# A change to a kernel

A Trainium2 kernel in Tile. Each change is traced through the code before it is run; then its result is given, and at the end why.

## The inputs

From the reference program:

~~~python
D_MODEL = 1024
BATCH = 1
SEQ = 2048
DEPTH = 2
GRID_W = 64
CTX_LEN = 256
EPS = 1e-6
N_DIR = 2
CONV_K = 3
SSD_HEADS = 6
SSD_HEAD_DIM = 64
SSD_GROUPS = 2
SSD_HPG = SSD_HEADS // SSD_GROUPS
SSD_STATE = 64
SSD_CHUNK = 128
SSD_WIDTH = SSD_HEADS * SSD_HEAD_DIM
GDN_HEADS = 4
GDN_HEAD_DIM = 64
GDN_CHUNK = 64
GDN_WIDTH = GDN_HEADS * GDN_HEAD_DIM
ATTN_Q_HEADS = 6
ATTN_KV_HEADS = 2
ATTN_GROUP = ATTN_Q_HEADS // ATTN_KV_HEADS
ATTN_HEAD_DIM = 64
ATTN_WIDTH = ATTN_Q_HEADS * ATTN_HEAD_DIM
ATTN_KV_WIDTH = ATTN_KV_HEADS * ATTN_HEAD_DIM
ATTN_BLOCK = 128
ROPE_THETA = 10000.0
D_MIX = SSD_WIDTH + GDN_WIDTH + ATTN_WIDTH
CONV_SPLITS = (SSD_WIDTH, SSD_GROUPS * SSD_STATE, SSD_GROUPS * SSD_STATE, GDN_WIDTH, GDN_WIDTH, GDN_WIDTH)
CONV_DIM = sum(CONV_SPLITS)
PROJ_SPLITS = (CONV_DIM, SSD_WIDTH, N_DIR * SSD_HEADS, GDN_WIDTH, N_DIR * GDN_HEADS, N_DIR * GDN_HEADS,
               ATTN_WIDTH, ATTN_KV_WIDTH, ATTN_KV_WIDTH, ATTN_WIDTH)
def setup_inputs(seed: int = 0) -> dict:
    key = jax.random.key(seed)
    ks = jax.random.split(key, 24)
    f32 = jnp.float32
    def nrm(k, shape, s):
        return jax.random.normal(k, shape, f32) * s
    def dt_bias_init(k, shape):
        dt = jnp.exp(jax.random.uniform(k, shape, f32, math.log(1e-3), math.log(1e-1)))
        return dt + jnp.log(-jnp.expm1(-dt))
    return {
        'x': nrm(ks[0], (BATCH, SEQ, D_MODEL), 1.0),
        'c': nrm(ks[1], (BATCH, D_MODEL), 1.0),
        'ctx': nrm(ks[2], (BATCH, CTX_LEN, D_MODEL), 1.0),
        'c_ctx': nrm(ks[3], (D_MODEL,), 1.0),
        'norm_w': 1.0 + nrm(ks[4], (DEPTH, D_MODEL), 0.02),
        'w_mod': nrm(ks[5], (DEPTH, D_MODEL, 3 * D_MODEL), D_MODEL ** -0.5),
        'b_mod': nrm(ks[6], (DEPTH, 3 * D_MODEL), 0.01),
        'w_in': nrm(ks[7], (DEPTH, D_MODEL, PROJ_DIM), D_MODEL ** -0.5),
        'conv_w': nrm(ks[8], (DEPTH, CONV_K, CONV_DIM), CONV_K ** -0.5),
        'conv_b': nrm(ks[9], (DEPTH, CONV_DIM), 0.01),
        'ssd_A_log': jnp.log(jax.random.uniform(ks[10], (DEPTH, N_DIR, SSD_HEADS), f32, 1.0, 16.0)),
        'ssd_dt_bias': dt_bias_init(ks[11], (DEPTH, N_DIR, SSD_HEADS)),
        'ssd_D': 1.0 + nrm(ks[12], (DEPTH, SSD_HEADS), 0.1),
        'ssd_norm_w': 1.0 + nrm(ks[13], (DEPTH, SSD_WIDTH), 0.02),
        'gdn_A_log': jnp.log(jax.random.uniform(ks[14], (DEPTH, N_DIR, GDN_HEADS), f32, 1.0, 16.0)),
        'gdn_dt_bias': dt_bias_init(ks[15], (DEPTH, N_DIR, GDN_HEADS)),
        'gdn_norm_w': 1.0 + nrm(ks[16], (DEPTH, GDN_HEAD_DIM), 0.02),
        'q_norm_w': 1.0 + nrm(ks[17], (DEPTH, ATTN_HEAD_DIM), 0.02),
        'k_norm_w': 1.0 + nrm(ks[18], (DEPTH, ATTN_HEAD_DIM), 0.02),
        'w_out': nrm(ks[19], (DEPTH, D_MIX, D_MODEL), D_MIX ** -0.5),
    }
def setup_inputs(seed=0):
    import zlib
    import numpy as np
    out = dict(_drawn_inputs(seed))
    spreads = {}
    factors = {'ctx': 3.143,
     'norm_w': 3.513,
     'b_mod': 3.564,
     'conv_b': 8.0,
     'ssd_D': 22.448,
     'ssd_norm_w': 14.906,
     'gdn_norm_w': 8.0,
     'q_norm_w': 8.0,
     'k_norm_w': 8.0}
    for name, (base, spread) in spreads.items():
        noise = np.random.default_rng([zlib.crc32(name.encode()), seed]).standard_normal(out[name].shape)
        drawn = base * np.exp(spread * noise) if base else spread * noise
        out[name] = jnp.asarray(drawn.astype(out[name].dtype))
    for name, factor in factors.items():
        out[name] = (out[name] * factor).astype(out[name].dtype)
    return out
~~~

## The kernel

This version passes the check below. Parts that the changes do not touch are left out, as marked.

~~~python
from contextlib import ExitStack
import numpy as np
import concourse.bass as bass
import concourse.tile as tile
from concourse import mybir
from concourse._compat import with_exitstack
F32 = mybir.dt.float32
F32R = mybir.dt.float32r
AF = mybir.ActivationFunctionType
ALU = mybir.AluOpType
AX = mybir.AxisListType
PSUM = bass.MemoryType.PSUM
DRAM = bass.MemoryType.DRAM
P = 128
D = 1024
KD = D // P
LC, LX = 256, 2048
NTOK = LC + LX
NT = NTOK // P
TC = LC // P
DEPTH = 2
EPS = 1e-6
CONV = 1408
NM = CONV // P
PROJ = 3100
NAT0 = CONV
QKV0 = 2076
AZ0 = 2716
# ... lines 29 to 34 stand in the diff
    k = np.arange(P)
    kk, ii = k[:, None], k[None, :]
    same = (kk // 64) == (ii // 64)
    loc = np.arange(64)[None, :]
    kl = kk % 64
    parts = dict(
        ident=np.eye(P),
        suf=kk > ii, sub=kk < ii, lef=kk <= ii, geb=kk >= ii,
        guf=(kk > ii) & same, gub=(kk < ii) & same, glef=(kk <= ii) & same, ggeb=(kk >= ii) & same,
        cle=kl <= loc, cge=kl >= loc, clt=kl < loc, cgt=kl > loc,
        ones=np.ones((P, P)),
        par=(kk // 64) == np.arange(2)[None, :],
        two=(kk % 2) == np.arange(2)[None, :],
    )
    off, arrs, o = {}, [], 0
    for n, a in parts.items():
# ... lines 51 to 53 left out
        arrs.append(a)
# ... lines 55 to 68 left out
def hybrid_kernel(ctx, tc, x, c, ctx_in, c_ctx, norm_w, w_mod, b_mod, w_in, conv_w, conv_b, ssd_A_log,
# ... lines 70 to 72 left out
    const = ctx.enter_context(tc.tile_pool(reuse_waits="tile", name="const", bufs=1))
    lay = ctx.enter_context(tc.tile_pool(reuse_waits="tile", name="lay", bufs=2))
    dram = ctx.enter_context(tc.tile_pool(name="dram", bufs=1, space=DRAM))
# ... lines 76 to 79 left out
    def cc(n):
        o, w = C_OFF[n]
        return cst[:, o:o + w]
    ident = cc("ident")
# ... lines 84 to 90 left out
    with tc.tile_pool(reuse_waits="tile", name="ini", bufs=1) as ini:
        th = ini.tile([P, 2, KD], F32, name="th")
        nc.scalar.activation(out=th, in_=cl, func=AF.Tanh, scale=0.5)
        nc.vector.scalar_tensor_tensor(out=th, in0=th, scalar=1.0, in1=cl, op0=ALU.add, op1=ALU.mult)
        nc.vector.tensor_scalar(out=th, in0=th, scalar1=0.5, scalar2=None, op0=ALU.mult)
        nc.vector.tensor_copy(sch[:, :, 0:2].rearrange("p k j -> p j k"), th)
        nc.vector.tensor_tensor(out=sch[:, :, 2:4].rearrange("p k j -> p j k"), in0=th,
                                in1=sch[:, :, 0:2].bitcast(F32).rearrange("p k j -> p j k"), op=ALU.subtract)
# ... lines 99 to 102 left out
    qt_d = dram.tile([P, HQ, NTOK], F32, name="qt_d")
# ... lines 104 to 111 left out
    sr_d = dram.tile([HQ * NTOK], F32, name="sr_d")
    sm_d = dram.tile([HQ * NTOK], F32, name="sm_d")
    xn_d = dram.tile([NT, P, 384], F32, name="xn_d")
    mx_d = dram.tile([D, NTOK], F32, name="mx_d")
# ... lines 116 to 121 left out
    def constants():
        nc.sync.dma_start(cst, cst_in)
        nc.gpsimd.tensor_copy(identr, ident)
        for n in maskr:
            nc.gpsimd.tensor_copy(maskr[n], cc(n))
# ... lines 127 to 132 left out
    def layer_vectors(l, L, ps=None):
        lv = L[0]
        with ExitStack() as vx:
            vp = vx.enter_context(tc.tile_pool(reuse_waits="tile", name="vec", bufs=1))
            if ps is None:
                pool = vx.enter_context(tc.tile_pool(reuse_waits="tile", name="vps0", bufs=1, space=PSUM, side="right"))
# ... lines 139 to 147 left out
            pt = ps("ptv")
            nc.tensor.transpose(pt[:, 0:80], rows, ident[:80, :80])
            nc.vector.tensor_copy(lv, pt[:, 0:80])
            nc.vector.tensor_scalar(out=lv[:, 32:76], in0=lv[:, 32:76], scalar1=0.5, scalar2=None, op0=ALU.mult)
            nc.vector.tensor_scalar(out=lv[:, 79:80], in0=lv[:, 79:80], scalar1=0.5, scalar2=None, op0=ALU.mult)
    def layer_rows(l, L):
# ... lines 154 to 159 left out
        for a, src in enumerate((q_norm_w, k_norm_w)):
            nc.sync.dma_start(qkw[:, a, :], src[l:l + 1, :].to_broadcast([P, 64]))
    def modulation(l, L, ps=None, parts=(0, 1), hook=None, wmp=None):
# ... lines 163 to 165 left out
        early = ps is None
        with ExitStack() as vx:
            if ps is None:
                pool = vx.enter_context(tc.tile_pool(reuse_waits="tile", name="vps1", bufs=1, space=PSUM, side="right"))
                ps = lambda name: pool.tile([P, 512], F32, name=name, bufs=2 if name == "pmv" else 1)
            if early:
                wmp = vx.enter_context(tc.tile_pool(reuse_waits="tile", name="wm", bufs=6, side="right"))
            for nb in (0, 2, 1, 3, 4, 5):
                if (0 if nb < 4 else 1) not in parts:
                    continue
                ns = slice(nb * 512, nb * 512 + 512)
                pm = ps("pmv")[0:4, :]
                kn = 2
                for kh in range(KD // kn):
                    if hook and nb == 0 and kh == 3:
                        hook()
                    ks = slice(kn * kh, kn * kh + kn)
                    wt = wmp.tile([P, kn, 512], F32, name="wmt")
                    nc.sync.dma_start(wt, wm[:, ks, ns])
                    wh = wmp.tile([P, kn, 512], F32R, name="wmh")
                    nc.scalar.copy(out=wh, in_=wt)
                    wl = wmp.tile([P, kn, 512], F32R, name="wml")
                    eng = nc.gpsimd if kh % 2 == 1 else nc.vector
                    eng.tensor_tensor(out=wl, in0=wt, in1=wh.bitcast(F32), op=ALU.subtract)
                    for k in range(kn):
                        for i, w in enumerate((wh, wl)):
# ... lines 192 to 195 left out
                two = cc("two")[0:4, :]
                if nb < 4:
                    pt = ps("pmt")[:, 0:8]
                    for j in range(4):
                        nc.tensor.matmul(pt[:, 2 * j:2 * j + 2], mr[:, j * P:(j + 1) * P], two, start=True, stop=True)
                    mt = mod[nb % 2][:, 4 * (nb // 2):4 * (nb // 2) + 4, :]
                    nc.vector.tensor_tensor(out=mt, in0=pt.rearrange("p (j c) -> p j c", c=2),
                                            in1=lv[:, 4 * nb:4 * nb + 4, None].to_broadcast([P, 4, 2]), op=ALU.add)
                    if nb >= 2:
                        nc.vector.scalar_tensor_tensor(out=mt, in0=mt, scalar=1.0,
                                                       in1=lv[:, 16 + 4 * nb:20 + 4 * nb, None].to_broadcast([P, 4, 2]), op0=ALU.add, op1=ALU.mult)
                else:
                    pt = ps("pmt")[0:2, :]
# ... lines 209 to 214 left out
    for l in range(DEPTH):
# ... lines 216 to 226 left out
        kv = kvx.enter_context(tc.tile_pool(reuse_waits="tile", name="kv", bufs=1, side="right" if l % 2 else "left"))
        khh = kv.tile([P, HK, NTOK], F32R, name="khh")
        klo = kv.tile([65, HK, NTOK], F32R, name="klo")
        v1 = kv.tile([P, NT, 129], F32, name="v1")
        gates = lay.tile([P, NT, 28], F32, name="gates", bufs=1)
        with ExitStack() as ax:
            xp = ax.enter_context(tc.tile_pool(reuse_waits="tile", name="xp", bufs=2))
            npool = ax.enter_context(tc.tile_pool(reuse_waits="tile", name="np", bufs=2))
            hp = ax.enter_context(tc.tile_pool(reuse_waits="tile", name="hp", bufs=1))
            wtp = ax.enter_context(tc.tile_pool(reuse_waits="tile", name="wtp", bufs=2))
            wp = ax.enter_context(tc.tile_pool(reuse_waits="tile", name="wp", bufs=2))
            cp = ax.enter_context(tc.tile_pool(reuse_waits="tile", name="cp", bufs=2))
            ptr = ax.enter_context(tc.tile_pool(reuse_waits="tile", name="ptr", bufs=3, space=PSUM))
            pmm = ax.enter_context(tc.tile_pool(reuse_waits="tile", name="pmm", bufs=5, space=PSUM))
# ... lines 241 to 248 left out
            def qk_tile(t, ps, h0, nh):
# ... lines 250 to 277 left out
                nq = min(nh, HQ - h0)
                hl = npool.tile([P, 5, 2, 64], F32R, name="hl")
                nc.scalar.copy(out=hl[:, :nq, 0, :], in_=xq[:, :nq, :])
                nc.vector.tensor_tensor(out=hl[:, :nq, 1, :], in0=xq[:, :nq, :], in1=hl[:, :nq, 0, :].bitcast(F32), op=ALU.subtract)
                if nh > nq:
                    nc.scalar.copy(out=hl[:, 1:3, :, :], in_=xq[:, 1:3, None, :].to_broadcast([P, 2, 2, 64]))
                    nc.vector.tensor_tensor(out=hl[:, 3:5, 0, :], in0=xq[:, 1:3, :], in1=hl[:, 1:3, 0, :].bitcast(F32), op=ALU.subtract)
                    nc.vector.tensor_copy(hl[:, 3:5, 1, 0:1], cc("ones")[:, 0:2, None])
                qo = npool.tile([P, 5, P], F32R, name="qo", bufs=1)
                ts = slice(t * P, (t + 1) * P)
                for a, b in ((0, 3), (3, 5)):
                    pt = ptr.tile([P, 4, P], F32R, name="ptq", tag="pt")
                    for i in range(a, b):
                        w = 65 if nh > nq and i >= 3 else P
                        nc.tensor.transpose(pt[0:w, i - a, :], hl[:, i, :, :].rearrange("p a d -> p (a d)")[:, 0:w], identr)
                    pf = pt.bitcast(F32)
                    if nh == nq:
                        nc.scalar.copy(out=qo[:, a:b, :], in_=pf[:, 0:b - a, :])
                    elif a == 0:
                        nc.scalar.copy(out=qo[:, 0:1, :], in_=pf[:, 0:1, :])
                        nc.scalar.copy(out=khh[:, :, ts], in_=pf[:, 1:3, :])
                    else:
                        nc.scalar.copy(out=klo[:, :, ts], in_=pf[0:65, 0:2, :])
                nc.sync.dma_start(qt_d[:, h0:h0 + nq, ts], qo[:, :nq, :].bitcast(F32))
            def prep(t0, tb):
                j = 1 if t0 + tb < TC else 0
                xs = []
                for u in range(2):
# ... lines 306 to 311 left out
                    nc.vector.tensor_scalar(out=ss[:, 0:1], in0=ss[:, 0:1], scalar1=1.0 / D, scalar2=EPS,
                                            op0=ALU.mult, op1=ALU.add)
                    rsqrt(ss[:, 1:2], ss[:, 0:1], 1)
                    nc.vector.tensor_scalar(out=xt, in0=xt, scalar1=ss[:, 1:2], scalar2=None, op0=ALU.mult)
                    xs.append(xt)
                sl = slice(tb * P, tb * P + 256)
                for k2 in range(KD // 2):
                    pt = ptr.tile([P, 2, 256], F32, name="pt")
                    for kq in range(2):
                        k = 2 * k2 + kq
                        for u in range(2):
                            nc.tensor.transpose(pt[:, kq, u * P:(u + 1) * P], xs[u][:, k * P:(k + 1) * P], ident)
                    ht = xp.tile([P, 2, 256], F32, name="ht")
                    for kq in range(2):
                        k = 2 * k2 + kq
                        nc.scalar.activation(out=ht[:, kq, :], in_=pt[:, kq, :], func=AF.Identity,
                                             bias=mod[k // 4][:, k % 4, j:j + 1], scale=mod[k // 4][:, 4 + k % 4, j:j + 1])
                    ks = slice(2 * k2, 2 * k2 + 2)
                    nc.vector.tensor_copy(hi[:, ks, sl], ht)
                    nc.vector.tensor_tensor(out=lo[:, ks, sl], in0=ht, in1=hi[:, ks, sl].bitcast(F32), op=ALU.subtract)
            def load_w(c0, w):
                wh = wp.tile([P, KD, w], F32R, name="wh", tag="wh")
                wl = wp.tile([P, KD, w], F32R, name="wl", tag="wl")
                for kh in range(2):
                    ks = slice(4 * kh, 4 * kh + 4)
                    wt = wtp.tile([P, 4, w], F32, name="wt", tag="wt")
                    nc.sync.dma_start(wt, w_l[:, ks, c0:c0 + w])
                    nc.scalar.copy(out=wh[:, ks, :], in_=wt)
                    nc.vector.tensor_tensor(out=wl[:, ks, :], in0=wt, in1=wh[:, ks, :].bitcast(F32), op=ALU.subtract)
                return wh, wl
            with (tc.high_priority() if l else ExitStack()):
# ... lines 343 to 346 left out
            for g, (t0, ntl) in enumerate(GRP):
                for bi, (kind, c0, w, arg) in enumerate(blocks):
                    if g == 0 and bi == 3:
                        nc.gpsimd.tensor_copy(v1[:, :, 64:65], cc("ones")[:, None, 0:1].to_broadcast([P, NT, 1]))
                    wh, wl = load_w(c0, w) if g or bi else w_first
                    if kind == "n":
                        for u in range(ntl):
# ... lines 354 to 360 left out
                            for k in range(KD):
                                a = slice(u * P, (u + 1) * P)
# ... lines 363 to 365 left out
                            if arg < 2:
                                zw = 334 if arg == 0 else 50
                                zn = cp.tile([P, 334], F32, name="zn", tag="zn")
                                if arg == 0:
                                    nc.scalar.activation(out=zn, in_=ps, func=AF.Tanh, scale=0.5)
                                    nc.vector.scalar_tensor_tensor(out=zn, in0=zn, scalar=1.0, in1=ps, op0=ALU.add, op1=ALU.mult)
                                    nc.sync.dma_start(zn_d[t, :, 0:334], zn)
                                else:
# ... lines 374 to 380 left out
                                    for o0, s0, n0 in ((0, 0, 50), (50, 62, 256)):
                                        nc.scalar.activation(out=zn[:, o0:o0 + n0], in_=ps[:, s0:s0 + n0], func=AF.Tanh, scale=0.5)
                                        nc.vector.scalar_tensor_tensor(out=zn[:, o0:o0 + n0], in0=zn[:, o0:o0 + n0], scalar=1.0,
                                                                       in1=ps[:, s0:s0 + n0], op0=ALU.add, op1=ALU.mult)
                                    nc.sync.dma_start(zn_d[t, :, 334:640], zn[:, 0:306])
                            else:
                                if arg == 2:
                                    qk_tile(t, ps, 0, 5)
                                else:
                                    nc.vector.tensor_copy(v1[:, t, 0:64], ps[:, 192:256])
                                    nc.vector.tensor_copy(v1[:, t, 65:129], ps[:, 256:320])
# ... lines 392 to 394 left out
                    else:
                        for m in range(w // P):
                            ch = c0 // P + m
# ... lines 398 to 408 left out
                            for sb, (s0, sn) in enumerate(((0, 256), (256, 512)) if g == 0 else ((0, 384), (384, 384))):
                                if last and g == 0 and sb == 0 and (kind == "z" or ch in (4, 5, 6)):
# ... lines 411 to 420 left out
                                if kind == "z":
                                    z = cp.tile([P, 512], F32, name="z", tag="z", bufs=1)
                                    nc.scalar.activation(out=z[:, :sn], in_=ps, func=AF.Tanh, scale=0.5)
                                    nc.vector.scalar_tensor_tensor(out=z[:, :sn], in0=z[:, :sn], scalar=1.0, in1=ps,
                                                                   op0=ALU.add, op1=ALU.mult)
                                    nc.sync.dma_start(zt_d[(arg + m) * P:(arg + m + 1) * P,
                                                           t0 * P + s0:t0 * P + s0 + sn], z[:, :sn])
                                else:
                                    d0 = s0 + 2 if g else s0 + 1 + sb
                                    nc.scalar.copy(out=raw[:, d0:d0 + sn], in_=ps)
                            if kind == "t":
                                nc.gpsimd.tensor_copy(halo[:, ch, :], raw[:, 768:770])
                                n0 = GT if g < 2 else GT + 1
                                acc = cp.tile([P, GT + 1], F32, name="acc", tag="acc", bufs=1)
                                th = cp.tile([P, GT + 1], F32, name="th", bufs=1)
                                nc.vector.tensor_scalar(out=acc[:, :n0], in0=raw[:, 1:1 + n0], scalar1=lv[:, 43 + ch:44 + ch],
                                                        scalar2=lv[:, 65 + ch:66 + ch], op0=ALU.mult, op1=ALU.add)
                                nc.vector.scalar_tensor_tensor(out=acc[:, :n0], in0=raw[:, 0:n0], scalar=lv[:, 32 + ch:33 + ch],
                                                               in1=acc[:, :n0], op0=ALU.mult, op1=ALU.add)
                                nc.vector.scalar_tensor_tensor(out=acc[:, :n0], in0=raw[:, 2:2 + n0], scalar=lv[:, 54 + ch:55 + ch],
                                                               in1=acc[:, :n0], op0=ALU.mult, op1=ALU.add)
                                nc.scalar.activation(out=th[:, :n0], in_=acc[:, :n0], func=AF.Tanh)
                                nc.vector.scalar_tensor_tensor(out=th[:, :n0], in0=th[:, :n0], scalar=1.0, in1=acc[:, :n0],
                                                               op0=ALU.add, op1=ALU.mult)
                                r0 = slice(ch * P, (ch + 1) * P)
                                if g == 0:
                                    nc.sync.dma_start(cv_d[r0, 0:256], th[:, 0:256])
                                    nc.sync.dma_start(cv_d[r0, 256:767], th[:, 257:768])
                                else:
                                    b0 = t0 * P - 1
                                    nc.sync.dma_start(cv_d[r0, b0:b0 + n0], th[:, :n0])
# ... lines 452 to 459 stand in the diff
            def banks(nx, n):
                psx.close()
                psg[:] = [nx and psx.enter_context(tc.tile_pool(reuse_waits="tile", name="ps_x", bufs=nx, space=PSUM)),
                          psx.enter_context(tc.tile_pool(reuse_waits="tile", name="ps_g", bufs=n, space=PSUM)), 0]
            def slot(name):
                return psg[1].tile([P, 512], F32, name=name, tag="g")
            def aslot(name):
                psg[2] += 1
                if psg[0] and psg[2] > 60 and psg[2] % 4 == 0:
                    return psg[0].tile([P, 512], F32, name=name, tag="x")
                return ps_s.tile([P, 512], F32, name=name, tag="s")
            banks(1, 3)
            nmz = [ap_.tile([P, 4, 65], F32R, name=f"nmz{i}", bufs=1) for i in range(2)]
            for i in range(2):
                nc.gpsimd.memset(nmz[i].bitcast(F32), 0.0)
# ... lines 475 to 482 stand in the diff
                st.update(q2=q2, qm=qm)
                kn = (k1t - k0t) * P
                pieces = [(a, min(512, kn - a)) for a in range(0, kn, 512)]
                nu = qn // P
                mx = ap_.tile([P, 4, 5], F32, name="mx", bufs=2)
                for u in range(nu):
                    for i, (a, n) in enumerate(pieces):
                        pq = aslot("pq")
                        nc.tensor.matmul(pq[:, :n], q2[:, u * P:(u + 1) * P], khh[:, kvh, k0t * P + a:k0t * P + a + n],
                                         start=True, stop=True)
                        nc.vector.tensor_reduce(mx[:, u, i:i + 1], pq[:, :n], axis=AX.X, op=ALU.max)
                        yield
                nz = nmz[next(turn) % 2]
                nc.vector.tensor_reduce(nz[:, 0:nu, 64:65], mx[:, 0:nu, 0:len(pieces)], axis=AX.X, op=ALU.max, negate=True)
                for _ in range(3):
                    yield
                pm = aslot("pm")
                for u in range(nu):
# ... lines 501 to 533 stand in the diff
                    pv()
                os_ = ap_.tile([65, 512], F32, name="os_", bufs=1)
                nc.scalar.copy(out=os_[:, :qn], in_=po[0:65, :qn])
# ... lines 537 to 542 stand in the diff
            def load_wo():
                wsp = bx.enter_context(tc.tile_pool(reuse_waits="tile", name="wsp", bufs=5, side="right"))
                dpool.append(wsp)
                dw = bx.enter_context(tc.tile_pool(reuse_waits="tile", name="dw", bufs=1, side="right"))
                wo = w_out[l].rearrange("(k p) n -> p k n", p=P)
                raw = []
                for k in range(KD):
                    ws = wsp.tile([P, D], F32, name="ws", tag="ws")
                    nc.sync.dma_start(ws, wo[:, k, :])
                    raw.append(ws)
                    if k >= 5 - 1:
                        split_wo(dw, raw.pop(0))
                    yield
                while raw:
                    split_wo(dw, raw.pop(0))
            def split_wo(dw, ws):
                k = len(woh)
                woh.append(dw.tile([P, D], F32R, name=f"woh{k}"))
                wol.append(dw.tile([P, D], F32R, name=f"wol{k}"))
                nc.scalar.copy(out=woh[k], in_=ws)
                nc.vector.tensor_tensor(out=wol[k], in0=ws, in1=woh[k].bitcast(F32), op=ALU.subtract)
            def sslot(name):
                return ps_s.tile([P, 512], F32, name=name, tag="s")
            def next_layer():
                if not last:
                    Ln.append(layer_tiles())
                    layer_vectors(l + 1, Ln[0], ps=sslot)
                    yield
                    yield from modulation(l + 1, Ln[0], ps=sslot, wmp=wmp)
                    layer_rows(l + 1, Ln[0])
# ... lines 573 to 580 stand in the diff
                    sm = ap_.tile([P, 24], F32, name="sm", bufs=2)
                    fl = slice(HQ * q0, HQ * (q0 + qn))
                    nc.sync.dma_start(sm[:, :w], sm_d[fl].rearrange("(p w) -> p w", w=w))
                    nc.vector.reciprocal(sm[:, :w], sm[:, :w])
                    nc.sync.dma_start(sr_d[fl].rearrange("(p w) -> p w", w=w), sm[:, :w])
                def adv(gs, n):
                    while n and gs:
                        if next(gs[0], gs) is gs:
                            gs.pop(0)
                        else:
                            n -= 1
                side_work = load_wo()
# ... lines 593 to 622 stand in the diff
            gpx = bx.enter_context(ExitStack())
            gp = gpx.enter_context(tc.tile_pool(reuse_waits="tile", name="gp", bufs=1))
            gqx = ExitStack()
            gq = gqx.enter_context(tc.tile_pool(reuse_waits="tile", name="gq", bufs=1))
            ot0 = TC if last else 0
            sp = gq.tile([P, NT, 20], F32, name="sp")
            al = gq.tile([P, NT, 20], F32, name="al")
            alh = gq.tile([P, NT, 20], F32R, name="alh")
            all_ = gq.tile([P, NT, 20], F32R, name="all_")
            be = gq.tile([P, NT, 8], F32, name="be")
            ecum = gq.tile([P, NT, 12], F32, name="ecum")
            dtd = gq.tile([P, NT, 12], F32, name="dtd")
            etg = gq.tile([P, NT, 2, 3], F32, name="etg")
            kdc = gp.tile([P, NT, 2, 4], F32, name="kdc")
            dsc = gp.tile([P, NT, 2, 4], F32, name="dsc")
            def gating():
                with tc.tile_pool(reuse_waits="tile", name="gw", bufs=1) as gw:
                    xg = gw.tile([P, NT, 20], F32, name="xg")
                    nc.vector.tensor_tensor(out=xg, in0=gates[:, :, 0:20], in1=rowv[:, None, 0:20].to_broadcast([P, NT, 20]), op=ALU.add)
                    e = gw.tile([P, NT, 20], F32, name="e")
                    nc.scalar.activation(out=e, in_=xg, func=AF.Abs)
                    nc.scalar.activation(out=e, in_=e, func=AF.Exp, scale=-1.0)
                    u = gw.tile([P, NT, 20], F32, name="u")
                    nc.vector.tensor_scalar(out=u, in0=e, scalar1=2.0, scalar2=None, op0=ALU.add)
# ... lines 647 to 654 left out
                    for q in (15, 13, 11, 9, 7, 5, 3):
                        nc.vector.scalar_tensor_tensor(out=p_, in0=p_, scalar=1.0 / q, in1=w, op0=ALU.add, op1=ALU.mult)
                    nc.vector.scalar_tensor_tensor(out=p_, in0=p_, scalar=1.0, in1=uf, op0=ALU.add, op1=ALU.mult)
                    nc.vector.tensor_scalar(out=xf, in0=xf, scalar1=0.0, scalar2=None, op0=ALU.max)
                    nc.vector.scalar_tensor_tensor(out=sp.rearrange("p a b -> p (a b)"), in0=p_, scalar=2.0, in1=xf,
                                                   op0=ALU.mult, op1=ALU.add)
                    na = gw.tile([P, 20], F32, name="na")
                    nc.scalar.activation(out=na, in_=rowv[:, 20:40], func=AF.Exp)
                    nc.vector.tensor_scalar(out=na, in0=na, scalar1=-1.0, scalar2=None, op0=ALU.mult)
                    nc.vector.tensor_tensor(out=al, in0=sp, in1=na[:, None, :].to_broadcast([P, NT, 20]), op=ALU.mult)
                    nc.scalar.copy(out=alh, in_=al)
                    nc.vector.tensor_tensor(out=all_, in0=al, in1=alh.bitcast(F32), op=ALU.subtract)
                    nc.scalar.activation(out=be, in_=gates[:, :, 20:28], func=AF.Tanh, scale=0.5)
                    nc.vector.tensor_scalar(out=be, in0=be, scalar1=0.5, scalar2=0.5, op0=ALU.mult, op1=ALU.add)
# ... lines 669 to 673 left out
                    for d, (m, m2) in enumerate((("glef", "guf"), ("ggeb", "gub"))):
                        ds_ = slice(4 * d, 4 * d + 4)
                        nc.scalar.activation(out=eg[:, :, ds_], in_=sums(cc(m), 12 + 4 * d, 4), func=AF.Exp)
                        pk = sums(cc(m2), 12 + 4 * d, 4)
                        for c in range(2):
                            nc.scalar.activation(out=kdc[(1 - d) * 64:(2 - d) * 64, :, 1 - c if d else c, :], in_=pk[c * 64:c * 64 + 64], func=AF.Exp)
                    for src, dst in ((be, be_d), (eg, eg_d)):
                        for d in range(2):
                            bi_ = gw.tile([P, 72], F32, name="bi_", bufs=2)
                            if dst is eg_d:
# ... lines 684 to 690 left out
                            if dst is eg_d:
# ... lines 692 to 695 left out
                    for ch in range(2):
                        pv = sums(cc("par")[:, ch:ch + 1].to_broadcast([P, P]), 12, 8)
                        for d in range(2):
                            hs = slice(d * 64, d * 64 + 64)
                            nc.scalar.activation(out=dsc[hs, :, 1 - ch if d else ch, :], in_=pv[hs, :, 4 * d:4 * d + 4], func=AF.Exp)
                    for d, (m, m2, o) in enumerate((("lef", "suf", 0), ("geb", "sub", 6))):
                        nc.scalar.activation(out=ecum[:, :, o:o + 6], in_=sums(cc(m), o, 6), func=AF.Exp)
                        nc.scalar.activation(out=dtd[:, :, o:o + 6], in_=sums(cc(m2), o, 6), func=AF.Exp)
                        pv = sums(cc("ones"), o, 6)
                        for g in range(2):
                            hs = slice(g * 64, g * 64 + 64)
                            nc.scalar.activation(out=etg[hs, :, d, :], in_=pv[hs, :, 3 * g:3 * g + 3], func=AF.Exp)
                    nc.vector.tensor_tensor(out=dtd, in0=dtd, in1=sp[:, :, 0:12], op=ALU.mult)
            def ssd_states(S):
                with tc.tile_pool(reuse_waits="tile", name="sw1", bufs=2) as sw:
                    nc.gpsimd.memset(S[:, 0, :, :], 0.0)
                    for t in range(NT):
                        xb = sw.tile([P, 4, P], F32, name="xb")
                        nc.sync.dma_start(xb, cv_d[0:512, t * P:(t + 1) * P].rearrange("(m p) n -> p m n", p=P))
                        pt = slot("pt")
                        for m in range(4):
                            nc.tensor.transpose(pt[:, m * P:(m + 1) * P], xb[:, m, :], ident)
                        xn = sw.tile([P, 6, 64], F32, name="xn")
                        nc.scalar.copy(out=xn.rearrange("p h d -> p (h d)"), in_=pt[:, 0:384])
                        bn = sw.tile([P, P], F32, name="bn")
                        nc.vector.tensor_copy(bn, pt[:, 384:512])
# ... lines 722 to 726 left out
                        pst = slot("pst")
                        for d in range(2):
                            for g in range(2):
                                nc.tensor.matmul(pst[g * 64:g * 64 + 64, d * 192:(d + 1) * 192], bn[:, g * 64:g * 64 + 64],
                                                 xd[:, d, 3 * g:3 * g + 3, :], start=True, stop=True)
                        if t < NT - 1:
                            nc.scalar.copy(out=S[:, t + 1, 0, :], in_=pst[:, 0:192])
                        if rev(t) < NT - 1:
                            nc.vector.tensor_copy(S[:, rev(t) + 1, 1, :], pst[:, 192:384])
                    for p in range(NT - 1):
# ... lines 737 to 740 left out
                        nc.vector.tensor_tensor(out=sv, in0=sv, in1=tm.rearrange("p h d -> p (h d)"), op=ALU.add)
            def ssd_out(S):
                with tc.tile_pool(reuse_waits="tile", name="sw2", bufs=2) as sw:
                    def front(t):
# ... lines 745 to 752 left out
                        nc.gpsimd.tensor_tensor(out=m1, in0=cc("geb")[:, None, :].to_broadcast([P, 6, P]),
                                                in1=sp[:, tr, 6:12, None].to_broadcast([P, 6, P]), op=ALU.mult)
                        for h in range(6):
                            nc.vector.scalar_tensor_tensor(out=m1[:, h, :], in0=cc("lef"), scalar=sp[:, t, h:h + 1], in1=m1[:, h, :],
                                                           op0=ALU.mult, op1=ALU.add)
# ... lines 758 to 762 left out
                        for g in range(2):
                            hs = slice(g * 64, g * 64 + 64)
                            h3 = slice(3 * g, 3 * g + 3)
                            pd = slot("pd")
                            for i, (m_, b_, r_) in enumerate((("suf", "lef", t), ("sub", "geb", tr))):
                                rr = sw.tile([P, 2, 3, P], F32R, name=f"rr{i}")
                                for h in range(3):
                                    o = 6 * i + 3 * g + h
                                    nc.scalar.activation(out=rr[:, 0, h, :], in_=cc(b_), func=AF.Copy, scale=alh[:, r_, o:o + 1].bitcast(F32))
                                nc.gpsimd.tensor_tensor(out=rr[:, 1], in0=cc(b_)[:, None, :].to_broadcast([P, 3, P]),
# ... lines 773 to 777 left out
                            nc.scalar.activation(out=ee.rearrange("p h n -> p (h n)"), in_=pd[:, 0:384], func=AF.Exp)
# ... lines 779 to 783 left out
                            for tt, o, r, c0 in ((t1, 0, t, 0), (t2, 6, tr, 192)):
                                nc.vector.tensor_tensor(out=tt[:, g], in0=po2[:, c0:c0 + 192].rearrange("p (h d) -> p h d", d=64),
# ... lines 786 to 788 left out
                        nc.gpsimd.tensor_tensor(out=y2, in0=y2, in1=xD.rearrange("p h d -> p (h d)"), op=ALU.add)
                        nc.gpsimd.tensor_tensor(out=yf, in0=yf, in1=y2, op=ALU.add)
                        return t, xn, zz, wq, yf, y2
                    def middle(t, xn, zz, wq, yf, y2):
# ... lines 793 to 795 left out
                        nc.vector.tensor_tensor(out=yf, in0=py[:, 0:384], in1=yf, op=ALU.add)
# ... lines 797 to 803 left out
                    def back(t, yf):
                        pt = slot("pt")
# ... lines 806 to 821 left out
            def gdn_pre(rq, tiles, gw):
                def front(t):
# ... lines 824 to 832 left out
                    pt = slot("ptg")
# ... lines 834 to 839 left out
                    c0 = 256 - nq * 64
# ... lines 841 to 900 left out
            def gdn_solve(t0, ntl):
                np_ = ntl * 16
                with tc.tile_pool(reuse_waits="tile", name="gs", bufs=1, side="right") as gs:
# ... lines 904 to 931 left out
            def behind(mm, prev):
                tc.add_manual_dep(mm.ins, prev.ins.name, mybir.DependencyInfo(
                    mybir.DependencyClass.NoSync, mybir.DependencyReason.DATA), reason="order")
            def gdn_chain(rq):
# ... lines 936 to 939 left out
                c0 = (slice(0, 32), slice(32, 64))
                c1 = (slice(32, 64), slice(0, 32))
                with ExitStack() as gx:
                    gr = gx.enter_context(tc.tile_pool(reuse_waits="tile", name="gr2", bufs=1))
                    gw = gx.enter_context(tc.tile_pool(reuse_waits="tile", name="gw2", bufs=2))
# ... lines 945 to 947 left out
                    S = gw.tile([P, 4, 64], F32, name="Sc")
# ... lines 949 to 1007 left out
                    def step(u, S, xu, kq, acv, kdw):
# ... lines 1009 to 1018 left out
                        for s in range(2):
# ... lines 1020 to 1032 left out
                            for h in range(4):
                                for d in range(2 if want_o else 0):
                                    mm = nc.tensor.matmul(po_[tk[d], h, :], kq[dk[d], 1, h, cs[d]], S[dk[d], h, :], start=(h == 0), stop=False)
# ... lines 1036 to 1038 left out
                                for d in range(2):
                                    mm = nc.tensor.matmul(pb[tk[d], h, :], xu[tk[d], (s, 1 - s)[d], h, :], r[tk[d], h, :], start=True, stop=True)
# ... lines 1041 to 1055 left out
                            S = Sn
# ... lines 1057 to 1061 left out
                    def out(u, ox, op_):
# ... lines 1063 to 1080 left out
                        pt = slot("pto")
# ... lines 1082 to 1090 left out
                    pend = None
                    nxt = prep(0)
                    for u in range(NT):
# ... lines 1094 to 1097 left out
                        pend = (u, *ox) if ox is not None else None
# ... lines 1099 to 1101 left out
            with tc.tile_pool(reuse_waits="tile", name="gw1", bufs=2, side="right") as gw:
# ... lines 1103 to 1105 left out
            with tc.tile_pool(reuse_waits="tile", name="sr", bufs=1) as sr:
                S = sr.tile([P, NT, 2, 192], F32, name="S")
# ... lines 1108 to 1119 left out
            if not last:
                kvx.close()
                wmp = bx.enter_context(tc.tile_pool(reuse_waits="tile", name="wm", bufs=4))
            dp0 = bx.enter_context(tc.tile_pool(reuse_waits="tile", name="dp0", bufs=2, side="right"))
            dp = bx.enter_context(tc.tile_pool(reuse_waits="tile", name="dp", bufs=2))
            def load_mix(t):
                ts = slice(t * P, (t + 1) * P)
                parts = []
                for c, (k0, k1) in enumerate(((0, 5), (5, 8))):
# ... lines 1129 to 1131 left out
                    if c == 1:
# ... lines 1133 to 1135 left out
                        q0, qn = (0, LC) if t < TC else (LC + (t - TC) // 4 * 512, 512)
# ... lines 1137 to 1167 left out
            pend, ahead = [], next_layer()
# ... lines 1169 to 1196 left out
def kernel(**inputs):
# ... lines 1198 to 1205 left out
    for name, a in given:
        arrays[f"in_{name}_dram"] = a
        args.append(nc.dram_tensor(f"in_{name}_dram", a.shape, _mybir.dt.from_np(a.dtype), kind="ExternalInput").ap())
    for i, (shape, dtype) in enumerate(_OUTS):
        dt = _mybir.dt.from_np(np.dtype(dtype))
        args.append(nc.dram_tensor(f"out_{i}_dram", shape, dt, kind="ExternalOutput").ap())
# ... lines 1212 to 1216 left out
~~~

## The check

Each version is built for the chip and then run in the instruction-level simulator with its race detector on. The run must end, and the outputs must be finite and agree with the reference within bounds. A version can fail by a data race, a semaphore race, a deadlock, NaN or inf, wrong values, a read of memory that it has not written, or a refusal by the build. The simulator fills memory that was never written with NaN and refuses most reads of bytes that still belong to an earlier tile. Tile gives a tile its slot at its first write; tiles of one tag take their slots in the order in which the code first writes them, while other ready work may be reordered; a deadlock over slots is found when the kernel is built.

## Change 1, to the kernel above

~~~diff
--- before.py
+++ after.py
@@ -29,6 +29,8 @@
 HS, HG, HQ, HK = 6, 4, 6, 2
 GRP = [(0, 6), (6, 6), (12, 6)]
 GT = 768
+PB = 6
+NS = 8
 def rev(t):
     return TC - 1 - t if t < TC else NT + TC - 1 - t
 def _consts():
@@ -452,8 +454,6 @@
         with ExitStack() as bx:
             splx = bx.enter_context(ExitStack())
             ap_ = splx.enter_context(tc.tile_pool(reuse_waits="tile", name="ap", bufs=2))
-            spl = splx.enter_context(tc.tile_pool(reuse_waits="tile", name="spl", bufs=2))
-            vh = []
             ps_s = bx.enter_context(tc.tile_pool(reuse_waits="tile", name="ps_s", bufs=3, space=PSUM))
             ps_o = bx.enter_context(tc.tile_pool(reuse_waits="tile", name="ps_o", bufs=1, space=PSUM))
             psx, psg = bx.enter_context(ExitStack()), []
@@ -475,8 +475,8 @@
             turn = iter(range(1000))
             def unit_max(h, q0, qn, k0t, k1t, st):
                 kvh = h // 3
-                q2 = ap_.tile([P, 512], F32R, name="q2", bufs=3)
-                qm = ap_.tile([65, 512], F32R, name="qm", bufs=3)
+                q2 = ap_.tile([P, 512], F32R, name="q2", bufs=4)
+                qm = ap_.tile([65, 512], F32R, name="qm", bufs=4)
                 with tc.high_priority():
                     nc.sync.dma_start(q2[:, :qn].bitcast(F32), qt_d[:, h, q0:q0 + qn])
                     nc.sync.dma_start(qm[0:64, :qn].bitcast(F32), qt_d[0:64, h, q0:q0 + qn])
@@ -501,33 +501,23 @@
                     nc.tensor.matmul(pm[0:65, u * P:(u + 1) * P], nz[:, u, :], identr, start=True, stop=True)
                 nc.scalar.copy(out=qm[64:65, :qn], in_=pm[64:65, :qn])
                 yield
-            def unit_main(h, q0, qn, k0t, k1t, st, sp=()):
+            def unit_main(h, q0, qn, k0t, k1t, st):
                 kvh = h // 3
                 q2, qm = st["q2"], st["qm"]
                 po = ps_o.tile([P, 512], F32, name="po", tag="po")
                 pend = []
                 def pv():
-                    kt, pe, ph, pl = pend.pop(0)
-                    vs = slice(kvh * 64, kvh * 64 + 65)
-                    ops = [(v1, pe)] if ph is None else [(vh[0], ph), (vh[1], ph), (vh[0], pl)]
-                    for j, (v, p) in enumerate(ops):
-                        nc.tensor.matmul(po[0:65, :qn], v[:, kt, vs], p[:, :qn], start=(kt == k0t and j == 0),
-                                         stop=(kt == k1t - 1 and j == len(ops) - 1))
+                    kt, pe = pend.pop(0)
+                    nc.tensor.matmul(po[0:65, :qn], v1[:, kt, kvh * 64:kvh * 64 + 65], pe[:, :qn], start=(kt == k0t), stop=(kt == k1t - 1))
                 for kt in range(k0t, k1t):
                     ks = slice(kt * P, (kt + 1) * P)
                     pt = aslot("pst")
                     nc.tensor.matmul(pt[:, :qn], khh[:, kvh, ks], q2[:, :qn], start=True, stop=False)
                     nc.tensor.matmul(pt[:, :qn], klo[:, kvh, ks], qm[:, :qn], start=False, stop=True)
-                    pe = ap_.tile([P, 512], F32, name="pe", bufs=4)
+                    pe = ap_.tile([P, 2, 512], F32, name="pe", bufs=PB)[:, 0]
                     nc.scalar.activation(out=pe[:, :qn], in_=pt[:, :qn], func=AF.Exp, scale=0.125)
-                    ph = pl = None
-                    if kt in sp:
-                        ph = spl.tile([P, 512], F32R, name="ph", bufs=2)
-                        pl = spl.tile([P, 512], F32R, name="pl", bufs=2)
-                        nc.scalar.copy(out=ph, in_=pe)
-                        nc.vector.tensor_tensor(out=pl, in0=pe, in1=ph.bitcast(F32), op=ALU.subtract)
-                    pend.append((kt, pe, ph, pl))
-                    if len(pend) > (3 if sp else 1):
+                    pend.append((kt, pe))
+                    if len(pend) > 1:
                         pv()
                     yield
                 while pend:
@@ -537,6 +527,64 @@
                 ob, sb_ = (0, 64) if kvh == 0 else (1, 0)
                 nc.sync.dma_start(sm_d[None, HQ * q0 + h * qn:HQ * q0 + (h + 1) * qn], os_[sb_:sb_ + 1, :qn])
                 nc.sync.dma_start(mx_d[640 + h * 64:704 + h * 64, q0:q0 + qn], os_[ob:ob + 64, :qn])
+                yield
+            def pair_max(h0, q0, qn, k0t, k1t, st):
+                st.update(q2=[], qm=[])
+                gens = []
+                for j in range(2):
+                    sj = {}
+                    g = unit_max(h0 + j, q0, qn, k0t, k1t, sj)
+                    for i, _ in enumerate(g):
+                        if i == 0:
+                            st["q2"].append(sj["q2"])
+                            st["qm"].append(sj["qm"])
+                        yield
+            def pair_main(h0, q0, qn, k0t, k1t, st):
+                kvh = (h0 // 3, (h0 + 1) // 3)
+                po = ps_o.tile([P, 512], F32, name="po", tag="po")
+                half = (slice(0, 64), slice(64, 128))
+                pend, acc = [], None
+                def visit(n, behind_mm):
+                    with tc.high_priority():
+                        for v in range(n):
+                            kt, pe = pend.pop(0)
+                            for j in range(2):
+                                c0 = kvh[j] * 65
+                                mm = nc.tensor.matmul(po[half[j]], v1[:, kt, c0:c0 + 64], pe[:, j], start=(kt == k0t), stop=(kt == k1t - 1))
+                                if v == 0 and j == 0:
+                                    behind(mm, behind_mm)
+                for kt in range(k0t, k1t):
+                    ks = slice(kt * P, (kt + 1) * P)
+                    pe = ap_.tile([P, 2, 512], F32, name="pe", bufs=PB)
+                    for j in range(2):
+                        pt = aslot("pst")
+                        nc.tensor.matmul(pt, khh[:, kvh[j], ks], st["q2"][j], start=True, stop=False)
+                        mm = nc.tensor.matmul(pt, klo[:, kvh[j], ks], st["qm"][j], start=False, stop=True)
+                        nc.scalar.activation(out=pe[:, j], in_=pt, func=AF.Exp, scale=0.125)
+                        if j == 0:
+                            yield
+                    if kt == k0t:
+                        pass
+                    elif kt == k0t + 1:
+                        acc = ap_.tile([P, 2, 512], F32, name="acc", bufs=1)
+                        nc.vector.tensor_tensor(out=acc, in0=pend[0][1], in1=pe, op=ALU.add)
+                    else:
+                        nc.vector.tensor_tensor(out=acc, in0=acc, in1=pe, op=ALU.add)
+                    pend.append((kt, pe))
+                    if len(pend) == 3:
+                        visit(2, mm)
+                    yield
+                visit(len(pend), mm)
+                os_ = ap_.tile([P, 512], F32, name="os2", bufs=1)
+                nc.scalar.copy(out=os_, in_=po)
+                pl = aslot("pl")
+                for j in range(2):
+                    nc.tensor.matmul(pl[half[j]], cc("ones")[:, 0:64], acc[:, j], start=True, stop=True)
+                sm_ = ap_.tile([65, 512], F32, name="sm_", bufs=1)
+                nc.scalar.copy(out=sm_, in_=pl[0:65])
+                for j in range(2):
+                    nc.sync.dma_start(sm_d[None, HQ * q0 + (h0 + j) * qn:HQ * q0 + (h0 + j + 1) * qn], sm_[64 * j:64 * j + 1])
+                nc.sync.dma_start(mx_d[640 + h0 * 64:768 + h0 * 64, q0:q0 + qn], os_)
                 yield
             Ln = []
             woh, wol, gate, dpool = [], [], [], []
@@ -573,8 +621,9 @@
             def attention():
                 big = [(h, LC + qb * 512, 512, 0, NT) for qb in range(LX // 512) for h in range(HQ)]
                 small = [] if last else [(h, 0, LC, 0, TC) for h in range(HQ)]
-                sb, ss_ = [{} for _ in big], [{} for _ in small]
-                mb = [unit_max(*un, st) for un, st in zip(big, sb)]
+                units = [(1, un) for un in big[:NS]] + [(2, un) for un in big[NS::2]]
+                sb, ss_ = [{} for _ in units], [{} for _ in small]
+                mb = [(unit_max if n == 1 else pair_max)(*un, st) for (n, un), st in zip(units, sb)]
                 ms = [unit_max(*un, st) for un, st in zip(small, ss_)]
                 def inv(q0, qn):
                     w = HQ * qn // P
@@ -593,30 +642,28 @@
                 with tc.high_priority():
                     for _ in mb[0]:
                         pass
-                for i, un in enumerate(big):
-                    if i == 13:
-                        for _ in range(2):
-                            vh.append(spl.tile([P, NT, 129], F32R, name=f"vh{len(vh)}", bufs=1))
-                        nc.scalar.copy(out=vh[0], in_=v1)
-                        nc.vector.tensor_tensor(out=vh[1], in0=v1, in1=vh[0].bitcast(F32), op=ALU.subtract)
-                    spn = () if i < 13 else range(NT)
+                at = 0
+                for i, (n, un) in enumerate(units):
                     nxt = ms[i:i + 1] + mb[i + 1:i + 2]
-                    left = (21 + 3) * (i + 1 < len(big)) + 3 * (i < len(small))
+                    left = (24 * units[i + 1][0] if i + 1 < len(units) else 0) + 6 * (i < len(small))
+                    steps = n * (NT - 4)
                     done = 0
-                    for j, _ in enumerate(unit_main(*un, sb[i], spn)):
-                        want = left * (j + 1) // (NT - 4)
+                    for j, _ in enumerate((unit_main if n == 1 else pair_main)(*un, sb[i])):
+                        want = left * (j + 1) // steps
                         adv(nxt, want - done)
                         done = max(done, want)
                     adv(nxt, 99)
                     if i < len(small):
                         for _ in unit_main(*small[i], ss_[i]):
                             pass
-                    if i >= 14:
-                        next(side_work, None)
-                    if i % HQ == HQ - 1:
-                        if small and i == HQ - 1:
+                    at += n
+                    for k in range(at - n, at):
+                        if k >= 14:
+                            next(side_work, None)
+                    if at % HQ == 0:
+                        if small and at == HQ:
                             inv(0, LC)
-                        inv(big[i][1], 512)
+                        inv(un[1], 512)
                     yield
                 for _ in side_work:
                     pass
~~~

### Trace

1. The hunks in order.
- Constants `PB = 6` and `NS = 8`.
- The pool `spl` (ph, pl, vh0, vh1) is removed.
- `q2` and `qm` go from 3 to 4 slots.
- `unit_main` loses the split path. Its `pe` becomes half of a `[P, 2, 512]` tile with 6 slots.
- New `pair_max` and `pair_main`: tags `pe`, `acc`, `os2`, `sm_`; PSUM `po` and aslot `pst`, `pl`; DRAM `sm_d`, `mx_d`.
- `attention` builds `units` from 8 singles and 8 pairs.
- The unit loop runs on `at`, with changed step counts, `inv` trigger and `side_work` calls.

2. Space. Removed per partition: pe 4×2048 = 8192, q2/qm 6×2048 = 12288, ph/pl 8192, two vh of 18×129×4 = 9288 B = 18576. That is 47248 B. Added: pe 6×4096 = 24576, q2/qm 16384, acc 4096, os2 2048, sm_ 2048, or 49152 B. Net growth is 1904 B before padding of the slots. `ap_` and `spl` both sat on `splx`, so the stack position is unchanged. The total depends on unprinted tiles and cannot be formed. A small residual risk stays.

3. Names. Is `behind` bound when `pair_main` calls it? It is defined after `gdn_solve`, later in the same layer body than `attention`. `attention` is a generator, so it runs only when driven. No printed line drives it before `def behind`; the driving lines are left out, and the first printed phase code after the definitions is `with tc.tile_pool(... name="gw1" ...)`. `vh` and `spl` have no remaining printed use. In `visit`, the inner `mm` is local and the parameter is `behind_mm`, so the caller's `mm` is intact.

4. Which pairs arise. `big` has 24 entries with h = index mod 6. `big[8::2]` gives h0 = 2, 4, 0, 2, 4, 0, 2, 4 at indices 8, 10, 12, 14, 16, 18, 20, 22. Every partner h0+1 has the same q0, since no h0 is 5. The covered indices are 8 to 23. Pair (2,3) has `kvh` = (0, 1), and the code indexes `kvh[j]` separately for khh, klo and v1.

5. `v1` columns. Writers: `v1[:, t, 0:64]` for kv head 0, `v1[:, :, 64:65]` the ones, `v1[:, t, 65:129]` for kv head 1. The reader uses `c0 = kvh[j] * 65`, so 0:64 or 65:129. The ones column is not needed, since the sums come from `acc`.

6. `pair_main` by hand, NT = 18.
- kt=0: pe0 both halves written by the two activations, no acc, pend 1.
- kt=1: acc = `pend[0][1]` + pe, and pend[0] is still kt 0; pend 2.
- kt=2: acc += pe2, pend 3, `visit(2, mm)` pops kt 0 (start) and kt 1, leaving kt 2.
- kt=10: pend was 8, 9; it becomes 3 long, and 8 and 9 are popped.
- kt=16: pops 14, 15. kt=17: pend 16, 17, and the last `visit` pops both, with stop at 17.

All 18 tiles enter both po and acc once.

7. Could the second half's `start=True` wipe the first? Half 0 writes partitions 0-63, half 1 partitions 64-127, in one bank. The Trainium skill's PSUM page says the clear covers the bank times the quadrants written, so quadrants 0-1 and 2-3 are independent. Each output is 64×512 fp32, one 2 KiB bank, starting at partition 0 or 64. Both contract over all 128 rows, so these are column tiles and not different row tiles. The form already appears in `pst[g * 64:g * 64 + 64, ...]`.

8. Does `high_priority` let PV matmuls run out of order? Only v=0, j=0 gets the manual edge. Within one half, successive kt writes overlap in po, so Tile's write-after-write dependency orders them. The other half writes the same bank of the po tile, so it keeps queue order behind the v=0, j=0 matmul; besides that it needs its pe (written by an activation, tracked) and the po slot. The edge target `mm` is the klo matmul, traced before the visit and with no dependence on it: no cycle.

9. Slots.
- pe: live at most two in pend plus one new, 3 of 6.
- s slots: each pst is consumed by its exp before the next yield, and each pq is reduced before its yield. `pm` is copied before its yield. Code order keeps at most one live.
- po has one slot; the next pair's first write waits for `os_` to be copied, and that copy is earlier in code.
- acc has one slot, released by the `pl` matmuls before the next pair. Every wait points backward in code order.

10. q2/qm: the running pair holds two and the next pair's maxima take two, making 4 of 4. Unit 7 with the first pair holds 3. Singles with a small unit hold 3. With the old count of 3 a pair overlap would have jammed; `bufs=4` covers it.

11. `pair_max`: `unit_max` does `st.update(q2=q2, qm=qm)` before its first yield, so at i==0 `sj` is filled. Yields per full unit: 4×5 pieces + 3 + 1 = 24; per pair 48, matching `24 * units[i + 1][0]`. A small unit: 2×1 + 3 + 1 = 6, matching. `adv(nxt, 99)` drains whatever remains, so row 64 of both qm tiles is written before `pair_main`. nmz is reused alternately, with tracked accesses and columns 0-63 still zero.

12. Tail. `os_` copies all 128 rows of po, all written. `pl[half[j]]` takes ones (128×64) against `acc[:, j]`, fp32 on both sides, legal. Rows 0-63 hold head 0's sum and rows 64-127 head 1's. `sm_` copies `pl[0:65]`, all written, and rows 0 and 64 go to `sm_d` at `HQ * q0 + (h0 + j) * qn`, the old layout. `mx_d` rows 640+64·h0 to 768+64·h0 are the two heads in order. The sum covers the same exponentials, so normalisation agrees; full fp32 replaces the hi/lo split, so precision does not drop.

13. Single-unit pe: `[:, 0]` gives a [P, 512] view. The unused half is never read there. v1 and pe with start and stop at the ends equal the former non-split path.

14. Outer loop. `at` runs 1..8, 10, ..., 24, with multiples of 6 at 6, 12, 18, 24. At 6, `inv(0, LC)` runs after small[5], since i=5. `un[1]` is the query start for both kinds. `side_work` is called for k = 14..23, ten times as before, then drained. The attention generator now yields 16 times instead of 24. The consumers of those yields are left out; a fixed count above 16 without a default would fail, but nothing printed shows one.

15. Weighing. No certain fault appears. The riskiest new access is the pair of accumulation groups in one po bank under raised priority; `half = (slice(0, 64), slice(64, 128))` closes it by keeping the quadrants apart. What remains is about 1900 B of space and the unseen pacing of attention. The forecast is that the version passes.

Verdict before the run: it passes the check (chance of passing: 83 in 100).

### Result

The version passed the check. It also gave the right result on a Trainium2 chip.

## Why change 1 passed

A near version deadlocked:

~~~text
DeadlockException: Deadlock detected!
Tile q2_16204 (needed by I-16206, InstDMACopy from kernel.py::481) is waiting for a slot of tag 'q2' (without tag= or offset=, a tile's tag is its name) of pool 'ap' (bufs=3); all of that tag's slots are held by q2_12490, q2_12604, q2_16050.
Tile qm_16205 (needed by I-16207, InstDMACopy from kernel.py::482) is waiting for a slot of tag 'qm' (without tag= or offset=, a tile's tag is its name) of pool 'ap' (bufs=3); all of that tag's slots are held by qm_12491, qm_12605, qm_16051.
[cut]
~~~

From that version to this one:

~~~diff
--- before.py
+++ after.py
@@ -476,6 +476,6 @@
             def unit_max(h, q0, qn, k0t, k1t, st):
                 kvh = h // 3
-                q2 = ap_.tile([P, 512], F32R, name="q2", bufs=3)
-                qm = ap_.tile([65, 512], F32R, name="qm", bufs=3)
+                q2 = ap_.tile([P, 512], F32R, name="q2", bufs=4)
+                qm = ap_.tile([65, 512], F32R, name="qm", bufs=4)
                 with tc.high_priority():
                     nc.sync.dma_start(q2[:, :qn].bitcast(F32), qt_d[:, h, q0:q0 + qn])
~~~

The easiest break is the slot count of `q2` and `qm`. While `pair_main` runs, both entries of its `st["q2"]` and `st["qm"]` are read until its last `kt`. In the same interval `adv(nxt, want - done)` drives the next `pair_max`, whose two `unit_max` calls write two more of each. That makes 2 + 2 = 4 live tiles, and `bufs=4` holds them.

The near version had `bufs=3`. Its message says q2_16204 waits while q2_12490, q2_12604 and q2_16050 hold all the slots, and `qm` shows the same pattern. Likely the first two belong to the running pair and q2_16050 to the next pair's first head, with q2_16204 its second.

The running pair's remaining scores come later in the code and take PSUM tiles of tag "s" through `aslot`. Likely those tiles queue behind the second head's `pq` tiles, which need the missing q2, so the running pair can never release its slots. That tag order is the rule stated with the check; the held slots come from the message.

The two halves of `po` are safe for another reason: they lie on partitions 0-63 and 64-127, and the Trainium skill's PSUM page limits a `start=True` clear to the bank and the quadrants written.

The trace in hindsight. The forecast was right. Step 10 decided it: it counted 4 of 4 slots and said that with 3 "a pair overlap would have jammed", which the near run bears out; it did not spell out the cycle. The pass settles the growth of about 1900 B in step 2, the binding of `behind` in step 3, and the 16 yields of step 14, which all rested on left-out lines. The chip run also gave the right result, so the two accumulation groups in one bank of step 7 held there.

To carry over. When a unit of work in a software pipeline becomes a pair, count for each input tag the tiles of the running pair plus those prefetched for the next, and check `bufs` against that sum, since later work of the running pair may queue behind the prefetch on another tag.
